# A change to a kernel

A Trainium2 kernel in raw Bass. Each change is traced through the code before it is run; then its result is given, and at the end why.

## The inputs

From the reference program:

~~~python
D_MODEL = 1024
BATCH = 1
SEQ = 512
DEPTH = 2
DEC_BATCH = 1
DEC_SEQ = 256
PAST_LEN = 128
N_META = 16
RMS_EPS = 1e-6
NEG = -1e30
M_HEADS = 4
M_DK = 128
M_DV = 256
M_CHUNK = 64
M_PAD = M_CHUNK - N_META
M_QK_W = M_HEADS * M_DK
M_V_W = M_HEADS * M_DV
M_IN_W = 2 * M_QK_W + 2 * M_V_W + 4 * M_HEADS
D_HEADS = 8
D_HD = 64
D_QK_W = D_HEADS * 2 * D_HD
D_V_W = D_HEADS * 2 * D_HD
D_IN_W = 2 * D_QK_W + D_V_W
ROPE_THETA = 500000.0
ROPE_DIM = D_HD // 4
Q_BLOCK = 128
FF = -(-8 * D_MODEL // (3 * 256)) * 256
N_M_LAYERS = (DEPTH + 1) // 2
N_D_LAYERS = DEPTH // 2
kernel_name = "hybrid_bidir_mlstm_diffattn_encoder"
_drawn_inputs = setup_inputs
def setup_inputs(seed: int = 0) -> dict:
    key = jax.random.key(seed)
    ks = jax.random.split(key, 24)
    f32 = jnp.float32
    def nrm(k, shape, scale):
        return jax.random.normal(k, shape, f32) * scale
    fg_off = jnp.concatenate([jnp.zeros((M_HEADS,), f32), jnp.linspace(3.0, 6.0, M_HEADS, dtype=f32),
                              jnp.zeros((M_HEADS,), f32), jnp.linspace(3.0, 6.0, M_HEADS, dtype=f32)])
    return {
        "x_prompt": nrm(ks[0], (BATCH, SEQ, D_MODEL), 1.0),
        "x_sample": nrm(ks[1], (DEC_BATCH, DEC_SEQ, D_MODEL), 1.0),
        "meta_tokens": nrm(ks[2], (N_META, D_MODEL), 1.0),
        "norm_mix": 1.0 + nrm(ks[3], (DEPTH, D_MODEL), 0.05),
        "norm_ffn": 1.0 + nrm(ks[4], (DEPTH, D_MODEL), 0.05),
        "m_w_in": nrm(ks[5], (N_M_LAYERS, D_MODEL, M_IN_W), D_MODEL ** -0.5),
        "m_b_gate": fg_off[None, :] + nrm(ks[6], (N_M_LAYERS, 4 * M_HEADS), 0.1),
        "m_g_head": 1.0 + nrm(ks[7], (N_M_LAYERS, M_DV), 0.05),
        "m_w_out": nrm(ks[8], (N_M_LAYERS, M_V_W, D_MODEL), M_V_W ** -0.5),
        "d_w_in": nrm(ks[9], (N_D_LAYERS, D_MODEL, D_IN_W), D_MODEL ** -0.5),
        "d_g_q": 1.0 + nrm(ks[10], (N_D_LAYERS, D_HD), 0.05),
        "d_g_k": 1.0 + nrm(ks[11], (N_D_LAYERS, D_HD), 0.05),
        "d_lam_q1": nrm(ks[12], (N_D_LAYERS, D_HD), 0.1),
        "d_lam_k1": nrm(ks[13], (N_D_LAYERS, D_HD), 0.1),
        "d_lam_q2": nrm(ks[14], (N_D_LAYERS, D_HD), 0.1),
        "d_lam_k2": nrm(ks[15], (N_D_LAYERS, D_HD), 0.1),
        "d_g_sub": 1.0 + nrm(ks[16], (N_D_LAYERS, 2 * D_HD), 0.05),
        "d_w_out": nrm(ks[17], (N_D_LAYERS, D_V_W, D_MODEL), D_V_W ** -0.5),
        "ffn_w_in": nrm(ks[18], (DEPTH, D_MODEL, 2 * FF), D_MODEL ** -0.5),
        "ffn_w_out": nrm(ks[19], (DEPTH, FF, D_MODEL), FF ** -0.5),
    }
def setup_inputs(seed=0):
    import zlib
    import numpy as np
    out = dict(_drawn_inputs(seed))
    spreads = {}
    factors = {'d_lam_q2': 200.0, 'd_lam_q1': 2.996}
    for name, (base, spread) in spreads.items():
        noise = np.random.default_rng([zlib.crc32(name.encode()), seed]).standard_normal(out[name].shape)
        drawn = base * np.exp(spread * noise) if base else spread * noise
        out[name] = __import__('jax').numpy.asarray(drawn.astype(out[name].dtype))
    for name, factor in factors.items():
        out[name] = (out[name] * factor).astype(out[name].dtype)
    return out
~~~

## The kernel

This version passes the check below. Parts that the changes do not touch are left out, as marked.

~~~python
import math
from contextlib import ExitStack
import concourse.bass as bass
from concourse import mybir
F32 = mybir.dt.float32
F32R = mybir.dt.float32r
ALU = mybir.AluOpType
ACT = mybir.ActivationFunctionType
AX = mybir.AxisListType
P = 128
D = 1024
KT = D // P
META = 16
LENS = (META + 512, META + 256)
T = sum(LENS)
HT = T // 2
KP = KT // 2
# ... lines 18 to 23 left out
M_HEADS, M_DK, M_DV = 4, 128, 256
# ... lines 25 to 29 left out
TILES = [(s, t0, min(P, LENS[s] - a)) for s in (0, 1) for a in range(0, LENS[s], P)
# ... lines 31 to 35 left out
NT = len(TILES)
# ... lines 37 to 39 left out
OUT0 = MIX0 + 6 * M_HEADS
MIX1 = OUT0 + KT
# ... lines 42 to 49 left out
YL_AT = {OUT0: 2 * M_HEADS, MIX1: 2 * M_HEADS, OUT1: 2 * M_HEADS + D_HEADS, FFN1: 2 * M_HEADS + D_HEADS}
# ... lines 51 to 113 left out
COPIES_AT = {MIX0 + 2: 3, MIX0 + 5: 1, MIX0 + 6: 2, MIX0 + 7: 2, MIX0 + 8: 2, MIX0 + 9: 2, MIX0 + 10: 1, MIX0 + 13: 1,
             MIX0 + 14: 1, MIX0 + 15: 1, MIX0 + 19: 1, MIX0 + 20: 1, MIX0 + 21: 1, MIX0 + 22: 1, OUT0 + 1: 1, OUT0 + 2: 1,
             OUT0 + 3: 1, OUT0 + 4: 1}
# ... lines 117 to 166 left out
def trunk(nc, x_prompt, x_sample, meta_tokens, norm_mix, norm_ffn, m_w_in, m_b_gate, m_g_head, m_w_out,
# ... lines 168 to 170 left out
    with ctx:
# ... lines 172 to 188 left out
        ss = sb("ss", [P, NT])
        rs = sb("rs", [P, NT])
# ... lines 191 to 197 left out
        Y_AT = 23 * ROW
# ... lines 199 to 201 left out
        yh, yl = place(Y_AT, ("yh", [P, KT, T], F32R), ("yl", [P, KT, T], F32R))
# ... lines 203 to 208 left out
        vh, wt, ce, dd, rd, maskb = place(SPLIT_X, ("vh", [P, NT, M_DV + 2], F32R), ("wt", [P, 5, LENS[0] + P], F32),
                                   ("ce", [P, NT, 4], F32), ("dd", [P, 2, 2], F32), ("rd", [P, 2, 2], F32),
                                          ("maskb", [P, P], F32))
        wtl, = place(SPLIT_X + 4 * NT * (M_DV + 2), ("wtl", [P, 5, LENS[0] + P], F32R))
        vl_parts = [y[:, KT - 2:KT, :].rearrange("p a b -> p (a b)")[:, 0:len(tiles) * (M_DV + 2)]
                    .rearrange("p (i c) -> p i c", i=len(tiles)) for y, tiles in zip((yh, yl), OF_SEQ)]
# ... lines 215 to 217 left out
        mrow, ce_all = place(WK_AT + 9 * ROW, ("mrow", [P, T], F32),
                             ("ce_all", [P, NT, 4, M_HEADS], F32))
        cq, ck, sq, sk, va, at = place(
            SPLIT_X, ("cq", [P, LENS[0]], F32), ("ck", [P, LENS[0]], F32), ("sq", [P, LENS[0]], F32),
            ("sk", [P, LENS[0]], F32), ("va", [P, 2, NT, P], F32), ("at", [P, 2, 5, P], F32))
        qk2, qkr, oss, mx, nb, sums, rsum, ratio, lv, lam, gsub, gswap, kd = place(
            WK_AT + 9 * ROW, ("qk2", [P, 2 * (NQ + NT)], F32), ("qkr", [P, 2, 2 * (NQ + NT)], F32),
# ... lines 225 to 250 left out
        ps = ctx.enter_context(nc.psum_tensor("ps", [P, 8, 512], F32))
# ... lines 252 to 310 left out
        roots_wide = spare[:, 0, 2:4, :].rearrange("p a b -> p (a b)")[:, 0:(NT - 1) * P].rearrange("p (i c) -> p i c", i=NT - 1)
        X_COLUMN = (0, 1, 2, 3, 5, 6, 4)
        key_roots = spare[:, 0, 6:8, :].rearrange("p a b -> p (a b)")[:, 0:NT * P]
# ... lines 314 to 334 left out
        square_sums = ps[:, 0, 2 * P:2 * P + 2 * (NQ + NT)]
# ... lines 336 to 345 left out
        acc_free, block_done = sem("acc_free"), sem("block_done")
# ... lines 347 to 350 left out
        vstep, astep, ones_set = sem("vstep"), sem("astep"), sem("ones_set")
# ... lines 352 to 363 left out
        pv_done, hn_ready, hsq_ready, hroot = sem("pv_done"), sem("hn_ready"), sem("hsq_ready"), sem("hroot")
# ... lines 365 to 423 left out
        def _(sp):
# ... lines 425 to 499 left out
            for hd in range(1, M_HEADS):
                for j in range(6):
                    n = MIX0 + hd * 6 + j
                    if j == 3:
                        sp.wait_ge(maxima_stored, 32)
                        sp.wait_ge(e_ready, hd * NT)
# ... lines 506 to 510 left out
            for j in range(2):
                weights(OUT0 + j, j, cols(m_w_out[0], j * P))
                sum_copies(OUT0 + j)
            sp.wait_ge(s_ready, M_HEADS * NT)
            sp.wait_ge(h_first_stored, 16)
            sp.dma_start(h[:, 0:2, :], h_first_kept).then_inc(h_first_back, 16)
            sp.wait_ge(pv_done, M_HEADS * NT)
            sp.wait_ge(h_stored, 16)
            sp.dma_start(h[:, KP:KT, :], h_kept).then_inc(h_back, 16)
            for j in range(2, KT):
                weights(OUT0 + j, j % 2, cols(m_w_out[0], j * P))
                sum_copies(OUT0 + j)
# ... lines 523 to 650 left out
        def _(pe):
            def run_block(n, slot, p, xs=(xh, xl), k_tiles=KT, between={}, tokens="all", free=True, k0=0, k1=None,
                          weave={}):
                if k0 == 0:
                    pe.wait_ge(w_split, n + 1)
                    if free and (not isinstance(n, int) or n > 1):
                        pe.wait_ge(acc_free, n - 1)
                parts = {"all": [(ps[:, 2 * p + half, 0:HT], half * HT, (half + 1) * HT) for half in range(2)],
                         "shared": [(flat(p)[:, a:b], META + a, META + b) for a, b in ((0, 512), (512, T - META))],
                         "inner": [(flat(p)[:, a:b], t, t + b - a) for a, b, t in SEGS],
                         "packed": [(flat(p)[:, a:b], a, b) for a, b, t in SEGS],
                         "first half": [(ps[:, 2 * p, 0:HT], 0, HT)],
                         "second half": [(ps[:, 2 * p + 1, 0:HT], HT, T)]}[tokens]
                for k in range(k0, k1 or k_tiles):
                    small = list(weave.get(k, ()))
                    for q, (w, x) in enumerate(((wh, xs[0]), (wh, xs[1]), (wl, xs[0]))):
                        for out, a, b in parts:
                            mm = pe.matmul(out, w[:, slot, k * P:(k + 1) * P], x[:, k, a:b], start=(k + q == 0),
                                           stop=(k == k_tiles - 1 and q == 2), skip_group_check=True)
                            for f in small[:1]:
                                f()
                            del small[:1]
                    if k == k_tiles - 1 and tokens != "first half":
                        mm.then_inc(block_done, 1)
                    for f in between.get(k, ()):
                        f()
# ... lines 677 to 692 left out
            def more_out_blocks(n0, tiles, tokens):
                with pe.Fori(1, KT // 2) as i:
                    for j in range(2):
                        run_block(n0 + 2 * i + j, j, j, (yh, yl), tiles, tokens=tokens)
# ... lines 697 to 716 left out
            def product(layer, s, j, k0=0, k1=None):
                tiles, n, n0 = k_tiles_of(s), PLACE[s, j], (MIX1, FFN1)[layer]
                if k0 == 0:
# ... lines 720 to 732 left out
                for k in range(k0, k1 or tiles):
                    if s == 0:
                        if k == 0 and j == 0:
                            pe.wait_ge(sxl_ready, KP * NPROD * layer + NPROD * (KP - 2) + 1)
                        if k == KP - 2 and k1:
# ... lines 738 to 746 left out
                if not k1:
                    mm.then_inc(prod_done, 1)
            def first_products():
# ... lines 750 to 754 left out
                product(1, 0, 0, k1=KP - 1)
                product(1, 0, 1, k1=KP - 1)
                add_late_squares(1)
                product(1, 0, 0, k0=KP - 1)
                product(1, 0, 1, k0=KP - 1)
# ... lines 760 to 814 left out
            def first_block(i):
                half, k = divmod(i, KT)
                run_block(MIX0, 0, 0, tokens=("first half", "second half")[half], k0=k, k1=k + 1)
# ... lines 818 to 840 left out
            def mlstm_head(hd, n, first=False, last=False):
# ... lines 842 to 844 left out
                        for half in range(2):
                            mm = pe.matmul(ps[:, 4 + 2 * d + half, 0:HT], ones[64 * d:64 * d + 32, :],
                                           wk[64 * d:64 * d + 32, 4, half * HT:(half + 1) * HT], start=True, stop=True)
                    mm.then_inc(mrep_done, 1)
                def turn_ce():
                    pe.wait_ge(mrep_ready, 2)
                    pe.wait_ge(gate_e, 2)
                    for i, (_, t0, tz) in enumerate(TILES):
                        mm = pe.transpose(flat(2)[0:tz, i * P:(i + 1) * P], cerow[:, t0:t0 + tz], ident)
                    mm.then_inc(ce_turned, 1)
                def turn_v(c):
                    if first:
                        pe.wait_ge(ce_kept, 4)
                    pe.wait_ge(acc_free, n + (3 + c))
                    for i, (_, t0, tz) in enumerate(TILES):
                        at_col = (i if i < 4 else {5: 4, 6: 5, 4: 6, 7: 7}[i]) * M_DV
                        mm = pe.transpose(flat(2)[0:tz, at_col + c * P:at_col + (c + 1) * P],
                                          wk[:, 6 + c, t0:t0 + tz], ident)
                    if c == 1:
                        mm.then_inc(v_turned, 1)
                def scores(j):
                    s, t0, tz = TILES[j]
                    if j < 2:
                        pe.wait_ge(vl_ready, hd * 5 + (2, 5)[j])
                    elif j == 5:
                        pe.wait_ge(hn_ready, hd * 8 + 5)
                    elif j != 6:
                        pe.wait_ge(wt_ready, hd * 8 + (j - 1))
                    if j == 0:
                        pe.wait_ge(qk_low, hd * 2 + 2)
                    base, columns = score_base(j), LENS[s] // 2 if s == 0 else LENS[s]
                    for t, (k, q) in enumerate(((high_rows, high_rows), (high_rows, low_rows), (low_rows, high_rows))):
                        for a in range(0, LENS[s], columns):
                            mm = pe.matmul(flat(2)[0:tz, base + a:base + a + columns], k[:, 1, t0:t0 + tz],
                                           q[:, 0, START[s] + a:START[s] + a + columns], start=(t == 0), stop=(t == 2),
                                           skip_group_check=True)
                    mm.then_inc(s_ready, 1)
                def read_state(i):
                    s, t0, tz = TILES[i]
                    tiles, a = OF_SEQ[s], t0 - START[s]
                    if i == tiles[0]:
                        pe.wait_ge(wtl_ready, hd * 8 + (tiles[-1] + 1))
                    elif i == 7:
                        pe.wait_ge(acc_free, n + 6)
                    elif i not in (1, 6):
                        pe.wait_ge(hn_ready, hd * 8 + (i - 1))
                    for d in range(2):
                        js = [j for j in tiles if (j <= i if d == 0 else j >= i)]
                        for j in js:
                            sz = TILES[j][2]
                            off = a + (sz if d == 0 else 0)
                            q = j - tiles[0]
                            high, low = weights_high(q, off + tz)[:, off:off + tz], wtl[:, q, off:off + tz]
                            passes = ((high, vh[:, j, :]),) if j in SHORT else \
                                ((high, vh[:, j, :]), (high, vl(j)), (low, vh[:, j, :]))
                            for t, (w, v) in enumerate(passes):
                                mm = pe.matmul(ps[0:tz, state_bank(i) + d, 0:M_DV + 2], w, v,
                                               start=(j == js[0] and t == 0), stop=(j == js[-1] and t == len(passes) - 1),
                                               skip_group_check=True)
                    mm.then_inc(pv_done, 1)
                def turn_y():
                    for c in range(2):
                        pe.wait_ge(hs_ready, hd + 1)
                        for i, (_, t0, tz) in enumerate(TILES):
                            mm = pe.transpose(flat(2)[:, c * 1024 + t0:c * 1024 + t0 + tz],
                                              hn(i)[0:tz, c * P:(c + 1) * P], ident[0:tz, 0:tz])
                        mm.then_inc(y_turned, 1)
                def call(f, *args):
                    return [lambda: f(*args)]
                run_block(n + 1, 1, 1, tokens="shared")
                run_block(n + 2, 0, 0, tokens="shared")
                run_block(n + 3, 1, 1, tokens="shared", between={2: [repeat_m], 4: [turn_ce], 7: call(turn_v, 0)} if first else {4: call(turn_v, 0)})
                tiles = {j + 2: call(scores, j) for j in OF_SEQ[0]}
                tiles = {0: call(turn_v, 1), **tiles}
                run_block(n + 4, 0, 0, tokens="shared", between=tiles)
                run_block(n + 5, 1, 1, tokens="shared", k1=2)
                for i in OF_SEQ[0]:
                    read_state(i)
                run_block(n + 5, 1, 1, tokens="shared", k0=2, between={3: call(scores, 5), 4: call(scores, 6) + call(scores, 7)})
                for i in OF_SEQ[1]:
# ... lines 925 to 932 stand in the diff
                    run_block(OUT0 + 1, 1, 1, (yh, yl), k0=KP - 1)
                    more_out_blocks(OUT0, KT, "all")
                else:
                    run_block(n + 6, 0, 0, tokens="shared")
                    turn_y()
            mlstm_head(0, MIX0, first=True)
            with pe.Fori(0, M_HEADS - 2) as i:
                mlstm_head(i + 1, i * 6 + (MIX0 + 6))
            mlstm_head(M_HEADS - 1, MIX0 + 6 * (M_HEADS - 1), last=True)
            ffn(0)
            def square_sum(i):
                if i < NQ:
                    lhs = q_sq[:, i * P:(i + 1) * P]
                elif i < NQ + NT - 1:
                    t0 = TILES[i - NQ][1]
                    lhs = k_sq[:, t0:t0 + P]
                else:
                    lhs = k_sq[:, T - META:T]
                mm = pe.matmul(square_sums[0:lhs.shape[1], 2 * i:2 * i + 2], lhs, cst[:, COMP:COMP + 2],
                               start=True, stop=True, skip_group_check=True)
                if i == NQ - 1:
                    mm.then_inc(qks_done, 1)
            def key_sums(g, k, done=None):
                def squares():
                    pe.wait_ge(qsq_ready, g * 2 + 1)
                    if done is not None:
                        pe.wait_ge(probs_ready, done)
                keys = [lambda i=i: square_sum(i) for i in range(NQ, NQ + NT)]
                return {k: [squares] + keys[0:4], k + 1: keys[4:]}
            def query_sums(g, k):
                queries = [lambda i=i: square_sum(i) for i in range(NQ)]
                return {k: [lambda: pe.wait_ge(qsq_ready, g * 2 + 2)] + queries[0:3], k + 1: queries[3:]}
            def turn_key_roots(g, part):
                if part == 0:
                    pe.wait_ge(lt_ready, g + 1)
                else:
                    pe.wait_ge(kn_part, g + 1)
                base = part * TILES[4][1]
                for i in ((0, 1, 2, 3), (5, 6, 4, 7))[part]:
                    _, t0, tz = TILES[i]
                    mm = pe.transpose(turn_bank[:, t0 - base:t0 - base + tz], key_roots[0:tz, i * P:(i + 1) * P],
                                      ident[0:tz, 0:tz])
                mm.then_inc(lt_turned, 1)
            def turn_values(hd, n, part):
                if part == 0:
                    pe.wait_ge(acc_free, n)
                else:
                    pe.wait_ge(va_ready, hd * 3 + 1)
                for q, i in enumerate(((0, 1, 2, 3), (5, 6, 4, 7))[part]):
                    _, t0, tz = TILES[i]
                    mm = pe.transpose(turn_bank[0:tz, q * P:(q + 1) * P], v_raw[:, t0:t0 + tz], ident)
                mm.then_inc(va_turned, 1)
            def turn_output(hd, odd, part):
                if part == 0:
                    pe.wait_ge(os_ready, hd + 1)
                else:
                    pe.wait_ge(ol_ready, hd + 1)
                a, b = O_PART[part]
                for i in range(a, b):
                    mm = pe.transpose(turn_bank[:, (i - a) * P:(i - a + 1) * P], on(odd, i), ident)
                mm.then_inc(o_turned, 1)
            def attn_scores(hd, odd, i, first=False):
                s = Q_SEQ[i]
                keys = LENS[s]
                if i == 0:
                    pe.wait_ge(kn_ready, hd + 1)
                if not (first and i == 0):
                    pe.wait_ge(probs_ready, hd * (2 * NQ) + 2 * i)
                both = scores_of(i)
                def component(c, a, b):
                    rows = slice(D_HD * c, D_HD * (c + 1))
                    return pe.matmul(both[:, c, a:b], wk[rows, odd, i * P:(i + 1) * P],
                                     wk[rows, 2 + odd, START[s] + a:START[s] + b], start=True, stop=True)
                if keys > 512:
                    between = ps[:, 1, :].rearrange("p (c k) -> p c k", c=512 // TAIL)[:, 0:512 // TAIL:512 // TAIL - 1, :]
                    pe.matmul(between, wk[:, odd, i * P:(i + 1) * P], kd[:, odd, :], start=True, stop=True,
                              skip_group_check=True)
                    component(0, 0, 512)
                    mm = component(1, TAIL, keys)
                else:
# ... lines 1013 to 1033 left out
            def head(hd, odd, n, first=False, last=False):
                even = 1 - odd
                def keys_block(k0, k1):
                    if k0 == 0:
                        pe.wait_ge(acc_free, n)
                    run_block(n, even, 3, free=False, k0=k0, k1=k1)
                def queries_block(k0, k1, **kw):
                    if k0 == 0:
                        pe.wait_ge(acc_free, n + 1)
                    run_block(n + 1, odd, 3, tokens="inner", free=False, k0=k0, k1=k1, **kw)
                def values_block(k0, k1, **kw):
                    if k0 == 0:
                        pe.wait_ge(acc_free, n + 2)
                    run_block(n + 2, even, 3, free=False, k0=k0, k1=k1, **kw)
                def beside(block, k0, k1, early, **kw):
                    if not last:
                        block(k0, k1, **kw)
                    elif early:
# ... lines 1052 to 1056 left out
                        run_block(OUT1 + q, q % 2, 3 if q < 3 else 0, (yh, yl), EARLY_K, tokens="packed", free=False,
                                  k0=e0, k1=e1)
# ... lines 1059 to 1115 left out
            run_block(MIX1 + 1, 1, 1, tokens="inner")
            pe.wait_ge(norm_root, 3)
            run_block(MIX1 + 2, 0, 3, k1=6, weave={**key_sums(0, 2), **query_sums(0, 4)})
            pe.wait_ge(acc_free, MIX1 + 2)
            run_block(MIX1 + 2, 0, 3, k0=6, k1=7)
            turn_key_roots(0, 0)
            run_block(MIX1 + 2, 0, 3, k0=7)
# ... lines 1123 to 1129 left out
            def whole(q, p, k0=0, k1=None):
                run_block(WHOLE1 + q, q, p, (yh, yl), tokens="packed", free=False, k0=k0, k1=k1)
            def rest(q, t, p):
                if t == 0:
                    pe.wait_ge(w_split, REST1 + q + 1)
                for k in range(EARLY_K, KT):
                    col = (4 * q + 2 * (k - EARLY_K) + t) * P
                    for w, x, part in ((wrh, yh, 0), (wrh, yl, 1), (wrl, yh, 2)):
# ... lines 1138 to 1143 left out
            whole(0, 3, k1=1)
            attend(D_HEADS - 1, 1, NQ - 1)
            whole(0, 3, k0=1, k1=5)
            turn_output(D_HEADS - 1, 1, 0)
            whole(0, 3, k0=5, k1=6)
            pe.wait_ge(yl_ready, YL_AT[OUT1] - 1)
            whole(0, 3, k0=6, k1=7)
            turn_output(D_HEADS - 1, 1, 1)
            pe.wait_ge(acc_free, WHOLE1)
            whole(1, 0, k1=2)
            pe.wait_ge(yl_ready, YL_AT[OUT1])
            whole(0, 3, k0=7)
            whole(1, 0, k0=2)
# ... lines 1157 to 1163 left out
            run_block(REST1 + 2, 0, 2, (yh, yl), tokens="packed", free=False)
            pe.wait_ge(acc_free, REST1 + 1)
            run_block(REST1 + 3, 1, 1, (yh, yl), tokens="packed", free=False)
            ffn(1)
        @block.vector
        def _(ve):
# ... lines 1170 to 1192 left out
            def add_block(m, p):
                ve.wait_ge(block_done, OUT0 + m + 1)
# ... lines 1195 to 1461 left out
            ve.tensor_copy(roots_wide, rs[:, 0:NT - 1].unsqueeze(2).to_broadcast([P, NT - 1, P])).then_inc(x_spread, 1)
# ... lines 1463 to 1501 left out
            def mlstm_head(hd, n, first=False):
# ... lines 1503 to 1526 left out
                if first:
                    ve.wait_ge(ce_turned, 1)
                    turned = flat(2).rearrange("p (i g c) -> p i g c", i=2 * NT, g=4)
# ... lines 1530 to 1532 left out
                else:
                    ve.wait_ge(e_ready, hd * NT)
                    ve.wait_ge(hn_ready, hd * NT)
# ... lines 1536 to 1575 left out
                def normalise(i):
# ... lines 1577 to 1590 left out
                    ve.scalar_tensor_tensor(hn(i)[0:tz, :], ps[0:tz, banks + 1, 0:M_DV], rd[0:tz, i % 2, 1:2],
                                            hn(i)[0:tz, :], ALU.mult, ALU.add).then_inc(hn_ready, 1)
# ... lines 1593 to 1617 left out
                ve.wait_ge(hn_ready, hd * 8 + 8)
# ... lines 1619 to 1627 left out
                for c in range(2):
                    split_low(wk[:, c, :], yh[:, bass.ds(hd * 2 + c, 1), :].rearrange("p a b -> p (a b)"),
                              yl[:, bass.ds(hd * 2 + c, 1), :].rearrange("p a b -> p (a b)"), hd * 2 + (c + 1), yl_ready)
# ... lines 1631 to 1658 left out
            def invert_key_roots(g, odd):
# ... lines 1660 to 1662 left out
                ve.tensor_copy(key_roots.rearrange("p (i f) -> p i f", i=2 * NT),
                               qkr[:, odd, 2 * NQ:].unsqueeze(2).to_broadcast([P, 2 * NT, D_HD])).then_inc(lt_ready, 1)
# ... lines 1665 to 1707 left out
            def deliver(hd, part):
# ... lines 1709 to 1713 left out
                ve.scalar_tensor_tensor(tile_of(yl, hd)[:, a:b], turn_bank[:, 0:b - a], gsub[:, 0:1],
                                        tile_of(yh, hd)[:, a:b].bitcast(F32), ALU.mult, ALU.subtract)\
# ... lines 1716 to 1805 left out
        def _(sc):
# ... lines 1807 to 1854 left out
            def combinations(layer, at):
# ... lines 1856 to 1862 left out
                def tile_complete(m):
                    if layer == 0:
                        sc.wait_ge(acc_free, OUT0 + m + 1)
# ... lines 1866 to 2096 left out
            def mlstm_head(hd, n, first=False):
# ... lines 2098 to 2137 left out
                def squares(i):
                    s, t0, tz = TILES[i]
                    sc.wait_ge(hn_ready, hd * 8 + (i + 1))
# ... lines 2141 to 2164 left out
                for c in range(2):
                    high(wk[:, c, :], yh[:, bass.ds(hd * 2 + c, 1), :].rearrange("p a b -> p (a b)"), hd * 2 + (c + 1))
# ... lines 2167 to 2175 left out
            def key_query_roots(g):
                sc.wait_ge(qks_done, g + 1)
                end = 2 * (NQ + NT - 1)
# ... lines 2179 to 2209 left out
            def deliver(hd, part):
# ... lines 2211 to 2213 left out
                sc.activation(tile_of(yh, hd)[:, a:b], turn_bank[:, 0:b - a], ACT.Copy, scale=gsub[:, 0:1])\
# ... lines 2215 to 2294 left out
~~~

## The check

Each version is built for the chip and then run in the instruction-level simulator with its race detector on. The run must end, and the outputs must be finite and agree with the reference within bounds. A version can fail by a data race, a semaphore race, a deadlock, NaN or inf, wrong values, a read of memory that it has not written, or a refusal by the build. The simulator fills memory that was never written with NaN and refuses most reads of bytes that still belong to an earlier tile.

## Change 1, to the kernel above

~~~diff
--- before.py
+++ after.py
@@ -925,8 +925,9 @@
                     read_state(i)
                 if last:
                     run_block(OUT0, 0, 0, (yh, yl), k1=KT - 2)
+                    run_block(OUT0 + 1, 1, 1, (yh, yl), k1=1)
                     turn_y()
-                    run_block(OUT0 + 1, 1, 1, (yh, yl), k1=KP - 1)
+                    run_block(OUT0 + 1, 1, 1, (yh, yl), k0=1, k1=KP - 1)
                     for k in range(KT - 2, KT):
                         pe.wait_ge(yl_ready, YL_AT[OUT0] - KT + k + 1)
                         run_block(OUT0, 0, 0, (yh, yl), k0=k, k1=k + 1)
~~~

### Trace

1. The diff has one hunk, inside `if last:` of the tensor engine's `mlstm_head`.
   - Added before `turn_y()`: `run_block(OUT0 + 1, 1, 1, (yh, yl), k1=1)`. It touches `wh`/`wl` slot 1, `yh`/`yl` k-tile 0, and PSUM with p=1, which is banks 2 and 3. It waits on `w_split` and `acc_free`.
   - After `turn_y()`, the continuation becomes `k0=1, k1=KP - 1`, which drops the k=0 waits there.

2. Arithmetic coverage. KT = 8 and KP = 4. The block runs k=0, then k=1 and 2, then `k0=KP - 1` = 3 through 7. `start=(k + q == 0)` is true only at k=0, q=0, for each half. `stop` and the `block_done` increment need k=7. Every k runs once, and `block_done` still rises once for this block. The sums are unchanged if nobody else uses banks 2 and 3 in between.

3. Are the operands of k=0 ready? Tile 0 of `yh`/`yl` comes from head 0, c=0. Block OUT0 reads the same tile just before, along with tiles 1 to 5. `vl_parts` alias tiles KT-2 and KT-1 only. The new early read meets no new address in y.

4. Does `turn_y` overwrite the open accumulation? It writes `flat(2)[:, c * 1024 + t0 ...]`. With 512 floats per bank this starts at bank 4 and covers 4,5 for c=0 and 6,7 for c=1. The open block sits in 2,3, so its has_written bits are not cleared: the Trainium skill's PSUM page limits the clear to the bank and quadrants written.

5. Who used banks 2 and 3 last? In the last head n = MIX0 + 18 and OUT0 = n + 6. Block n+5 runs with p=1 in banks 2,3 and finishes before `for i in OF_SEQ[1]: read_state(i)`. `read_state(7)` has a special wait: `elif i == 7: pe.wait_ge(acc_free, n + 6)`. In `run_block`, block m waits for `acc_free >= m - 1`, which frees the pair last used by block m-2. So the value n+6 means that block n+5 has been evacuated. A state read of tile 7 needs that only if `state_bank(7)` lies in block n+5's pair, banks 2,3. The definition of `state_bank` is left out, but that wait has no other printed purpose.

6. Who reads the state of tile 7? The vector engine's `normalise(7)` reads `ps[0:tz, banks + 1, 0:M_DV]` and then raises `hn_ready` to hd*8+8 = 32. The other direction's state is combined into `hn(7)` in the same routine.

7. Is the new k=0 matmul ordered after that read? The tensor queue after `read_state(7)` now holds OUT0 for k 0 to 5 in banks 0,1, then the added call. Its waits are `w_split >= OUT0 + 2` and `acc_free >= OUT0`. The second equals n+6, already met by `read_state(7)`, so it says nothing about tile 7. OUT0's own waits are `w_split >= OUT0 + 1` and `acc_free >= OUT0 - 1`. None names `hn_ready` or `hs_ready`.

8. What ordered it before? `turn_y` begins with `pe.wait_ge(hs_ready, hd + 1)`, which follows all normalised tiles. The first matmul of OUT0+1 stood behind it. Middle heads show the same shape: n+6 in p=0, `turn_y`, then the next head's first block in p=1. The moved matmul leaves that cover.

9. Could `w_split` cover it instead? Its increments are left out. The SP loads `weights(OUT0 + 1, ...)` before its `s_ready` wait, and slot 1 is free once block n+5 is done, before `read_state(5)`. A split may thus come before `normalise(7)`. If it comes after, the order would hold by chance. If it came only after the y splits that need `y_turned`, the moved wait would hang, since `turn_y` is now behind it. The printed lines decide neither.

10. Consequence of step 7. A matmul with `start=True` overwrites banks 2,3 over all partitions while the vector engine may still have to read tile 7's state there. The skill's PSUM page also makes such an access by two engines to one bank and quadrant a collision.

11. Weighing. Coverage, operands and `turn_y`'s banks close. The order between `normalise(7)`'s read and the added matmul has no printed wait, and that is the likely first failure, as a data race. A hang and a pass through hidden `w_split` placement remain possible.

Verdict before the run: it fails with a data race (chance of passing: 27 in 100).

### Result

The version failed with a data race.

~~~text
PsumBankConflict: PSUM bank conflict (core 0): PE WRITE(ps) and the earlier DVE READ(ps) both use PSUM bank 2, partitions 0-31, and nothing orders them: the earlier instruction is DVE instruction #496 and engine PE is only synchronized with DVE instructions through #482.
Prior Instruction I-15618 : DVE TensorScalarPtr wait:S[vstep]>=R[DVE_tmp_15615] out=[dt.float32@wk_set+1056:[[7200, 16], [1, 256]]] in=[dt.float32@ps_set+1024:[[4096, 16], [1, 256]], dt.float32@rd_set+2:[[4, 16], [1, 1]]] op0=AluOpType.mult reverse0=False op1=AluOpType.bypass reverse1=False apply_transpose=False is_tensor_scalar_addr=False is_scalar_tensor_tensor=False is_tensor_tensor_scan=False negate_second_output=False  update:S[vstep]++1
Current Instruction I-6011 :  PE Matmult wait:S[acc_free]>=24 out=[dt.float32@ps_set+1024:[[4096, 128], [1, 400]]] in=[dt.float32r@yh_set:[[6400, 128], [1, 400]], dt.float32r@wh_set+1024:[[2048, 128], [1, 128]]] start_tensor_calc=True stop_tensor_calc=False tile_size=(128, 128) tile_position=(0, 0) 
~~~

## Trying a fix

Steps 7 and 10 found it: PE's I-6011, waiting only `acc_free` 24, writes bank 2, where DVE's I-15618, #496, reads 16 partitions, and nothing orders them; PE is synchronized through #482. A repair can make the added call wait for `normalise(7)`, whose `hn_ready` increment follows both bank reads.

~~~diff
--- before.py
+++ after.py
@@ -926,4 +926,5 @@
                 if last:
                     run_block(OUT0, 0, 0, (yh, yl), k1=KT - 2)
+                    pe.wait_ge(hn_ready, hd * 8 + 8)
                     run_block(OUT0 + 1, 1, 1, (yh, yl), k1=1)
                     turn_y()
~~~

The last `hn_ready` increment comes from the instruction that reads bank 3 and the `hn(7)` written by the bank 2 read, so count 32 orders both reads before the added matmul. The vector engine waits for this same count, so it is reachable without `turn_y`. The block still starts ahead of `turn_y`. The main risk is a left-out reader of banks 2 and 3 that only `hs_ready` covered. Chance of passing: 90 in 100.

The patched version passed the check.

The run confirms, in the simulator and not on a chip, that the added wait orders the pair and can be reached before `turn_y()`. It cures the fault and keeps the added call ahead of `turn_y()`. That the bank 2 read fills `hn(7)` rests partly on left-out lines of `normalise`.

## Why change 1 failed

A block's `acc_free` wait in `run_block` covers the evacuation of an earlier block, not the reading of state that `read_state` put in the same banks later. Before the change, `pe.wait_ge(hs_ready, hd + 1)` in `turn_y()` stood ahead of the whole block and supplied that order.

The fault could also show on a chip: the Trainium skill's PSUM page says such accesses are not arbitrated, and an overlap raises `PSUM_COLLISION`. An early write would also replace the state. Not run on a chip.

The trace in hindsight. The forecast was right. Steps 5, 7 and 8 decided it, and they hold. Step 5 inferred the bank from a wait because `state_bank` is left out; the message bears it out. Step 8 took the meaning of `hs_ready` from its place, since its increment is left out.

Step 9 left two doubts about `w_split`. The message closes the first: it did not order the pair. The patched version closes the hang in the simulator, because it keeps the same early `w_split` wait ahead of `turn_y()` and ends.

To carry over. When part of a matmul block is moved ahead of another step, check which wait inside that step protected the block's PSUM banks. Check also whether the block's own count covers the latest reader of those banks, or only an earlier block's evacuation.
